# A change to a kernel

A Trainium2 kernel in Tile. Each change is traced through the code before it is run; then its result is given, and at the end why.

## The inputs

From the reference program:

~~~python
D_MODEL = 2048
BATCH = 1
SEQ = 256
DEPTH = 1
N_MEM = 256
HG_HEADS = 16
HG_KDIM = 128
HG_VDIM = 128
D_HG = HG_HEADS * HG_KDIM
D_HG_V = HG_HEADS * HG_VDIM
M2_HEADS = 32
M2_HEADDIM = 64
D_M2 = M2_HEADS * M2_HEADDIM
M2_GROUPS = 8
M2_DSTATE = 128
M2_CONV = 4
D_XBC = D_M2 + 2 * M2_GROUPS * M2_DSTATE
CHUNK = 64
XA_HEADS = 4
XA_HEADDIM = D_MODEL // XA_HEADS
D_FF = 5632
FFN_CONV = 3
NORM_EPS = 1e-6
M2_NORM_EPS = 1e-5
LB_FLOOR = 1e-30
IN_SPLITS = (D_HG, D_HG, D_HG_V, D_HG_V, D_M2, D_XBC, M2_HEADS, D_MODEL, D_MODEL)
N_IN = D_HG + D_HG + D_HG_V + D_HG_V + D_M2 + D_XBC + M2_HEADS + D_MODEL + D_MODEL
kernel_name = "hybrid_hgrn2_mamba2_gated_xattn_convglu"
_drawn_inputs = setup_inputs
def setup_inputs(seed: int = 0) -> dict:
    key = jax.random.key(seed)
    ks = jax.random.split(key, 32)
    L = DEPTH
    f32 = jnp.float32
    def nrm(k, shape, scale):
        return jax.random.normal(k, shape, f32) * scale
    dt0 = jnp.exp(jax.random.uniform(ks[8], (L, M2_HEADS), f32) * (math.log(0.1) - math.log(0.001))
                  + math.log(0.001))
    return {
        "x": nrm(ks[0], (BATCH, SEQ, D_MODEL), 1.0),
        "mem": nrm(ks[1], (BATCH, N_MEM, D_MODEL), 1.0),
        "mix_norm_g": 1.0 + nrm(ks[2], (L, D_MODEL), 0.02),
        "w_in": nrm(ks[3], (L, D_MODEL, N_IN), D_MODEL ** -0.5),
        "hg_lb_logits": 1.0 + nrm(ks[4], (L, D_HG), 0.3),
        "hg_norm_g": 1.0 + nrm(ks[5], (L, D_HG_V), 0.02),
        "m2_conv_w": nrm(ks[6], (L, M2_CONV, D_XBC), M2_CONV ** -0.5),
        "m2_conv_b": nrm(ks[7], (L, D_XBC), 0.02),
        "m2_dt_bias": dt0 + jnp.log(-jnp.expm1(-dt0)),
        "m2_A_log": jnp.log(jax.random.uniform(ks[9], (L, M2_HEADS), f32, 1.0, 16.0)),
        "m2_D": 1.0 + nrm(ks[10], (L, M2_HEADS), 0.1),
        "m2_norm_g": 1.0 + nrm(ks[11], (L, D_M2), 0.02),
        "w_branch_hg": nrm(ks[12], (L, D_HG_V, D_MODEL), D_HG_V ** -0.5),
        "w_branch_m2": nrm(ks[13], (L, D_M2, D_MODEL), D_M2 ** -0.5),
        "w_out": nrm(ks[14], (L, D_MODEL, D_MODEL), D_MODEL ** -0.5),
        "mem_norm_g": 1.0 + nrm(ks[15], (D_MODEL,), 0.02),
        "xa_norm_g": 1.0 + nrm(ks[16], (L, D_MODEL), 0.02),
        "xa_wq": nrm(ks[17], (L, D_MODEL, D_MODEL), D_MODEL ** -0.5),
        "xa_wkv": nrm(ks[18], (L, D_MODEL, 2 * D_MODEL), D_MODEL ** -0.5),
        "xa_wo": nrm(ks[19], (L, D_MODEL, D_MODEL), D_MODEL ** -0.5),
        "ffn_norm_g": 1.0 + nrm(ks[20], (L, D_MODEL), 0.02),
        "ffn_w_up": nrm(ks[21], (L, D_MODEL, 2 * D_FF), D_MODEL ** -0.5),
        "ffn_conv_w": nrm(ks[22], (L, FFN_CONV, D_FF), FFN_CONV ** -0.5),
        "ffn_conv_b": nrm(ks[23], (L, D_FF), 0.02),
        "ffn_w_down": nrm(ks[24], (L, D_FF, D_MODEL), D_FF ** -0.5),
        "final_norm_g": 1.0 + nrm(ks[25], (D_MODEL,), 0.02),
    }
def setup_inputs(seed=0):
    import zlib
    import numpy as np
    out = dict(_drawn_inputs(seed))
    spreads = {}
    factors = {'hg_norm_g': 5.746,
     'm2_conv_b': 4.096,
     'm2_norm_g': 6.069,
     'mem_norm_g': 8.0,
     'xa_norm_g': 8.0,
     'ffn_norm_g': 4.325,
     'ffn_conv_b': 6.233,
     'final_norm_g': 2.725}
    for name, (base, spread) in spreads.items():
        noise = np.random.default_rng([zlib.crc32(name.encode()), seed]).standard_normal(out[name].shape)
        drawn = base * np.exp(spread * noise) if base else spread * noise
        out[name] = __import__('jax').numpy.asarray(drawn.astype(out[name].dtype))
    for name, factor in factors.items():
        out[name] = (out[name] * factor).astype(out[name].dtype)
    return out
~~~

## The kernel

This version passes the check below. Parts that the changes do not touch are left out, as marked.

~~~python
from contextlib import ExitStack
import numpy as np
import concourse.bass as bass
import concourse.tile as tile
from concourse import mybir
from concourse._compat import with_exitstack
F32 = mybir.dt.float32
F32R = mybir.dt.float32r
I32 = mybir.dt.int32
U8 = mybir.dt.uint8
AF = mybir.ActivationFunctionType
ALU = mybir.AluOpType
AX = mybir.AxisListType
PSUM = bass.MemoryType.PSUM
DRAM = bass.MemoryType.DRAM
P = 128
T = 256
D = 2048
KD = D // P
FF = 5632
KF = FF // P
HEADS = 16
GROUPS = 8
EPS = 1e-6
M2_EPS = 1e-5
LN2 = 0.6931471805599453
LEVELS = (1, 2, 4, 8, 16, 32, 64)
PCOLS = {}
_off = 0
for _n, _w in (("mem_g", KD), ("mix_g", KD), ("xa_g", KD), ("ffn_g", KD),
               ("hg_g", KD), ("m2_g", KD), ("lb", KD), ("m2_cw", 128), ("m2_cb", 32),
               ("m2_d", KD), ("f_cw", KF * 3), ("f_cb", KF), ("dtb", 1), ("alog", 1)):
    PCOLS[_n] = (_off, _w)
    _off += _w
NPAR = _off
SMALL = 5
B = 32
NS = 6
NST = 7
def down_steps(half):
    rest = list(range(NST, KF // 2))
    if half:
        rest = rest[-4:] + rest[:-4]
    steps = []
    for s in range(NST):
        steps += [(False, rest.pop(0)) for _ in range(2 if s < NST - 1 else 1)] + [(True, s)]
    return steps + [(False, k) for k in rest]
MASKW = SMALL * B
CONSTW = P + T + P + B
@with_exitstack
def hybrid_trunk(ctx, tc, xT, memT, par, cst, msk, w_k0, w_ka, w_va, w_hg, w_hv, w_ghg, w_bhg, w_dt,
                 w_m2, w_gm2, w_bm2, w_out, w_q, w_o, w_up, w_dn, fin_g, outT):
    nc = tc.nc
    V, S, G, PE = nc.vector, nc.scalar, nc.gpsimd, nc.tensor
    cp = ctx.enter_context(tc.tile_pool(name="cp", bufs=1))
    dp = ctx.enter_context(tc.tile_pool(name="dp", bufs=1, space=DRAM))
    big = ctx.enter_context(tc.tile_pool(name="big", bufs=1))
    wp = ctx.enter_context(tc.tile_pool(name="wp", bufs=3))
    pj = ctx.enter_context(tc.tile_pool(name="pj", bufs=4, space=PSUM))
    pl = ctx.enter_context(tc.tile_pool(name="pl", bufs=2, space=PSUM))
    pm_ = ctx.enter_context(tc.tile_pool(name="pmisc", bufs=2, space=PSUM))
    pin = []
    def mm(*args, **kwargs):
        ins = PE.matmul(*args, **kwargs)
        if pin:
            tc.keep_in_program_order(ins)
# ... lines 67 to 76 left out
    NF = 2
# ... lines 78 to 88 left out
    sums = {len(order) - KF + KF // 2 * i + j for i in range(2)
            for j, (seven, _) in enumerate(down_steps(i)) if seven}
    AHEAD = 2
    WB = 5
    ready = []
    state = {"issued": 0, "used": 0}
    def halves(w, c, d):
        raw, cols, parts = w
        half = (cols // 256) * 128
        a, b = (0, half) if c < half else (half, cols)
        if c == a:
            hi = wp.tile([P, 1024], F32R, name="hi", bufs=WB)
            lo = wp.tile([P, 1024], F32R, name="lo", bufs=WB)
            parts.append((a, b, hi, lo))
        _, _, hi, lo = parts[-1]
        S.copy(out=hi[:, c - a:d - a], in_=raw[:, c:d])
        V.tensor_tensor(out=lo[:, c - a:d - a], in0=raw[:, c:d],
                        in1=hi[:, c - a:d - a].bitcast(F32), op=ALU.subtract)
    def fetch(pool=wp, name="raw", bufs=3):
        src = order[state["issued"]]
        state["issued"] += 1
        w = (pool.tile([P, 2048], F32, name=name, bufs=bufs), src.shape[1], [])
        return src, w
    def issue():
        seven = state["issued"] in sums
        src, w = fetch()
        cols = w[1]
        nc.sync.dma_start(out=w[0][:, 0:cols], in_=src)
        if seven:
            ready.append(seven_forms(w[0]))
            return
        half = (cols // 256) * 128
        halves(w, 0, half)
        halves(w, half, cols)
        ready.append(w[2])
    def seven_forms(raw):
        b11, b22, b12, b21 = [raw[:, 512 * i:512 * (i + 1)] for i in range(4)]
        forms = []
        def both(c, d):
            hi = wp.tile([P, 1024], F32R, name="hi", bufs=WB)
            lo = wp.tile([P, 1024], F32R, name="lo", bufs=WB)
            S.copy(out=hi[:, 0:d - c], in_=raw[:, c:d])
            V.tensor_tensor(out=lo[:, 0:d - c], in0=raw[:, c:d], in1=hi[:, 0:d - c].bitcast(F32),
                            op=ALU.subtract)
            forms.extend((hi[:, i:i + 512], lo[:, i:i + 512]) for i in range(0, d - c, 512))
        both(0, 1024)
        G.dma_start(out=b11, in_=b12, accum_op=ALU.add)
        G.dma_start(out=b12, in_=b22, accum_op=ALU.add)
        G.dma_start(out=b22, in_=b11, accum_op=ALU.add)
        both(0, 1024)
        both(1024, 2048)
        G.dma_start(out=b21, in_=b22, accum_op=ALU.add)
        both(1536, 2048)
        return forms
    background = []
    def step():
        pin.append(True)
        for gen in list(background):
            if next(gen, False) is False:
                background.remove(gen)
        pin.pop()
    def drain():
        while background:
            step()
    def pause(n):
        for _ in range(n):
            yield True
    def prefetch(ahead):
        while state["issued"] < min(state["used"] + ahead, len(order)):
            issue()
    def weights():
        step()
        prefetch(1 + AHEAD)
        state["used"] += 1
        parts = ready.pop(0)
        return parts if state["used"] - 1 in sums else viewer(parts)
    def viewer(parts):
        def view(j, width):
            for a, b, hi, lo in parts:
                if a <= j * width < b:
                    o = j * width - a
                    return hi[:, o:o + width], lo[:, o:o + width]
        return view
    def hl_run(ps, parts, first, last):
        n = len(parts) - 1
        for i, (wh, _, hl) in enumerate(parts):
            mm(ps, lhsT=wh, rhs=hl, start=first and i == 0, stop=False)
        for i, (_, wl, hl) in enumerate(parts):
            mm(ps[:, 0:T], lhsT=wl, rhs=hl[:, 0:T], start=False, stop=last and i == n)
    def mm_run(ps, w, items, first, last):
        hl_run(ps, [(*w(j, P), hl) for j, hl in items], first, last)
    def project(hl):
        w = weights()
        ps = pj.tile([P, 512], F32, name="proj")
        mm_run(ps, w, [(k, hl[:, k, :]) for k in range(KD)], True, True)
        return ps
    def project_tok(hl):
        ps = [pj.tile([P, 512], F32, name="proj") for _ in range(2)]
        for i in range(4):
            w = weights()
            for j in range(4):
                k = 4 * i + j
                wh, wl = w(j, 512)
                for g in range(2):
                    x1 = hl[:, k, g * P:(g + 1) * P]
                    x2 = hl[:, k, T + g * P:T + (g + 1) * P]
                    mm(ps[g], lhsT=x1, rhs=wh, start=(k == 0), stop=False)
                    mm(ps[g], lhsT=x1, rhs=wl, start=False, stop=False)
                    mm(ps[g], lhsT=x2, rhs=wh, start=False, stop=(k == KD - 1))
        return ps
    def join(pool, ps, out):
        tmp = pool.tile([P, T], F32, name="jt", bufs=2)
        S.copy(out=tmp, in_=ps[:, T:2 * T])
        V.tensor_tensor(out=out, in0=ps[:, 0:T], in1=tmp, op=ALU.add)
    def join_add(pool, ps, res, out):
        tmp = pool.tile([P, T], F32, name="jt", bufs=2)
        V.tensor_tensor(out=out, in0=ps[:, 0:T], in1=res, op=ALU.add)
        S.copy(out=tmp, in_=ps[:, T:2 * T])
        V.tensor_tensor(out=out, in0=out, in1=tmp, op=ALU.add)
    def split_scaled(dst, src, g):
        S.activation(out=dst[:, 0:T], in_=src, func=AF.Copy, scale=g)
        V.scalar_tensor_tensor(out=dst[:, T:2 * T], in0=src, scalar=g, in1=dst[:, 0:T].bitcast(F32),
                               op0=ALU.mult, op1=ALU.subtract)
    def split(dst, src):
        S.copy(out=dst[..., 0:T], in_=src)
        V.tensor_tensor(out=dst[..., T:2 * T], in0=src, in1=dst[..., 0:T].bitcast(F32), op=ALU.subtract)
    def rsqrt(out, ps, scale, eps_t):
        S.activation(out=out, in_=ps, func=AF.Ln, bias=eps_t, scale=scale)
        S.activation(out=out, in_=out, func=AF.Exp, scale=-0.5)
    def sumsq(pool, acc, src, first):
        if first:
            S.activation(out=acc, in_=src, func=AF.Square)
        else:
            sq = pool.tile([P, T], F32, name="sq", bufs=2)
            S.activation(out=sq, in_=src, func=AF.Square)
            V.tensor_tensor(out=acc, in0=acc, in1=sq, op=ALU.add)
    def row_rsqrt(pool, out, acc):
        ps = pm_.tile([P, 512], F32, name="misc")
        mm(ps[:, 0:T], lhsT=ones, rhs=acc, start=True, stop=True)
        rsqrt(out, ps[:, 0:T], 1.0 / D, eps_t)
    def col_rsqrt(out, acc):
        ps = pm_.tile([P, 512], F32, name="misc")
        for g in range(2):
            mm(ps[:, g:g + 1], lhsT=acc[:, g * P:(g + 1) * P], rhs=ones[:, 0:1],
                      start=True, stop=True)
        rsqrt(out, ps[:, 0:2], 1.0 / D, eps_t)
    s1 = big.tile([P, KD, 512], F32R, name="s1")
    s2 = big.tile([P, KD, 512], F32R, name="s2")
    par_t = cp.tile([P, NPAR], F32, name="par_t")
    cst_t = cp.tile([P, CONSTW], F32, name="cst_t")
    msk_t = cp.tile([P, MASKW], U8, name="msk_t")
    ones = cp.tile([P, P], F32, name="ones")
    eps_t = cp.tile([P, 1], F32, name="eps_t")
    eps2_t = cp.tile([P, 1], F32, name="eps2_t")
# ... lines 243 to 245 left out
    def pc(name, i=0, n=1):
        o, _ = PCOLS[name]
        return par_t[:, o + i:o + i + n]
    eye = cst_t[:, 0:P]
    smask = cst_t[:, P:P + T]
    tri = cst_t[:, P + T:P + T + P]
    eyeb = cst_t[:, P + T + P:CONSTW]
    kT_d = dp.tile([P, KD, T], F32, name="kT_d")
    h2_d = dp.tile([P, KD, T], F32, name="h2_d")
    cum_d = dp.tile([32, T], F32, name="cum_d")
    r_mc = cp.tile([P, 2], F32, name="r_mc")
    with tc.tile_pool(name="st", bufs=1) as st:
        mraw = st.tile([P, KD, T], F32, name="mraw")
        xraw = big.tile([P, KD, T], F32, name="h")
        mski = st.tile([P, MASKW], I32, name="mski")
        macc = st.tile([P, T], F32, name="macc")
        xacc = st.tile([P, T], F32, name="xacc")
        r_mb = st.tile([P, T], F32, name="r_mb")
        r_xb = st.tile([P, T], F32, name="r_xb")
        nc.scalar.dma_start(out=par_t[:, 0:7 * KD], in_=par[:, 0:7 * KD])
        nc.scalar.preload_act_table_set("natural_log_exp_and_others")
        wps = pm_.tile([P, 512], F32, name="misc")
        for _ in range(8):
            mm(wps[:, 0:P], lhsT=ones, rhs=ones, start=True, stop=True)
        pss = [pj.tile([P, 512], F32, name="proj") for _ in range(4)] \
            + [pl.tile([P, 512], F32, name="lev") for _ in range(NS - 4)]
        W = NS * P
        def first_block(k, raw):
            split_scaled(s1[:, k, :], mraw[:, k, :], pc("mem_g", k))
            hi = wp.tile([P, 1024], F32R, name="hi", bufs=WB)
            lo = wp.tile([P, 1024], F32R, name="lo", bufs=WB)
            for c, d in ((0, W // 2), (W // 2, W)) if k < 2 else ((0, W),):
                S.copy(out=hi[:, c:d], in_=raw[:, c:d])
                V.tensor_tensor(out=lo[:, c:d], in0=raw[:, c:d], in1=hi[:, c:d].bitcast(F32),
                                op=ALU.subtract)
            sumsq(st, macc, mraw[:, k, :], k == 0)
            return hi, lo
        def column(n, k):
            c = slice(n * P, (n + 1) * P)
            return parts[k][0][:, c], parts[k][1][:, c], s1[:, k, :]
        parts = {}
        for kk in range(KD // 2):
            raw = st.tile([P, 2 * W], F32, name="raw0", bufs=4)
            if kk == 0:
                for k in range(2):
                    nc.sync.dma_start(out=mraw[:, k, :], in_=memT[:, k, :])
                    nc.sync.dma_start(out=raw[:, k * W:(k + 1) * W],
                                      in_=w_k0[kk, :, k * W:(k + 1) * W])
            else:
                nc.sync.dma_start(out=mraw[:, 2 * kk:2 * kk + 2, :], in_=memT[:, 2 * kk:2 * kk + 2, :])
                nc.sync.dma_start(out=raw, in_=w_k0[kk])
            for i in range(2):
                k = 2 * kk + i
                parts[k] = first_block(k, raw[:, i * W:(i + 1) * W])
                if k < KD - 4:
                    cols = [column(n, k) for n in range(NS)]
                    for n, (wh, _, hl) in enumerate(cols):
                        mm(pss[n], lhsT=wh, rhs=hl, start=k == 0, stop=False)
                    for n, (_, wl, hl) in enumerate(cols):
                        mm(pss[n][:, 0:T], lhsT=wl, rhs=hl[:, 0:T], start=False, stop=False)
        for n in range(NS):
            hl_run(pss[n], [column(n, k) for k in range(KD - 4, KD)], False, True)
        prefetch(AHEAD)
        for n in range(KD):
            ps = pss[n] if n < len(pss) else project(s1)
            if n == 0:
                row_rsqrt(st, r_mb, macc)
                col_rsqrt(r_mc, macc)
            if n == 0:
                for k in range(0, KD, 4):
                    nc.sync.dma_start(out=xraw[:, k:k + 4, :], in_=xT[:, k:k + 4, :])
            if n == 8:
                nc.sync.dma_start(out=par_t[:, 7 * KD:NPAR], in_=par[:, 7 * KD:NPAR])
                nc.sync.dma_start(out=cst_t, in_=cst)
                nc.sync.dma_start(out=mski, in_=msk)
            if NS <= n < NS + 4:
                for k in range(4 * (n - NS), 4 * (n - NS) + 4):
# ... lines 323 to 325 left out
            if n >= 10:
                for k in range((n - 10) * KD // 6, (n - 9) * KD // 6):
                    u = st.tile([P, T], F32, name="u", bufs=2)
# ... lines 329 to 331 left out
            kt = st.tile([P, T], F32, name="kt", bufs=2)
# ... lines 333 to 335 left out
        V.tensor_copy(out=msk_t, in_=mski)
        lb = st.tile([P, 4, KD], F32, name="lb")
        V.tensor_tensor(out=lb[:, 0], in0=pc("lb", 0, KD), in1=pc("lb", 0, KD), op=ALU.subtract)
        S.activation(out=lb[:, 0], in_=lb[:, 0], func=AF.Exp)
        V.reciprocal(out=lb[:, 1], in_=lb[:, 0])
        V.tensor_tensor(out=lb[:, 0], in0=lb[:, 0], in1=lb[:, 1], op=ALU.mult)
        V.tensor_tensor(out=lb[:, 1], in0=lb[:, 0], in1=lb[:, 0], op=ALU.subtract)
        qsc = cp.tile([P, KD], F32, name="qsc")
        V.tensor_scalar(out=qsc, in0=lb[:, 1], scalar1=-(P ** -0.5), scalar2=P ** -0.5,
                        op0=ALU.mult, op1=ALU.add)
        V.tensor_scalar(out=lb[:, 2], in0=lb[:, 1], scalar1=1e-30, scalar2=2.0 ** 60,
                        op0=ALU.max, op1=ALU.mult)
        S.activation(out=lb[:, 3], in_=lb[:, 2], func=AF.Ln)
        lnl = cp.tile([P, KD], F32, name="lnl")
        nlnl = cp.tile([P, KD], F32, name="nlnl")
        V.tensor_scalar(out=lnl, in0=lb[:, 3], scalar1=-60.0 * LN2, scalar2=None, op0=ALU.add)
        V.tensor_scalar(out=nlnl, in0=lnl, scalar1=-1.0, scalar2=None, op0=ALU.mult)
    pm = big.tile([P, 2, D], F32, name="h")
    mx = ctx.enter_context(ExitStack())
    mp = mx.enter_context(tc.tile_pool(name="mp", bufs=1))
    ab = [mp.tile([P, 3 * P], F32, name=f"a{i}") for i in range(2)]
    for a in ab:
        G.memset(a, 0.0)
    ones_r = mp.tile([P, P], F32R, name="ones_r")
    V.tensor_copy(out=ones_r, in_=ones)
    def softplus_neg_abs(x, w, absolute=False):
        if not absolute:
            S.activation(out=w, in_=x, func=AF.Abs)
            x = w
        S.activation(out=w, in_=x, func=AF.Exp, scale=-1.0)
        S.activation(out=w, in_=w, func=AF.Ln, bias=1.0)
    def free(t, off, dims):
        return bass.AP(t.tensor, t.offset + off, [list(t.ap[0])] + [list(d) for d in dims])
    vtok = {}
    def hg_project(h):
        if h % 4 == 0:
            ps = project_tok(s2)
            v = mp.tile([P, 2, 512], F32, name="vc", bufs=2)
# ... lines 374 to 377 left out
        kq = mp.tile([P, 2, T], F32, name="kq", bufs=2)
        zz = mp.tile([P, 2, T], F32, name="sz", bufs=2)
        ps = project(s2)
        tmp = mp.tile([P, T], F32, name="jt", bufs=2)
        S.activation(out=tmp, in_=ps[:, T:2 * T], func=AF.Copy, scale=qsc[:, h:h + 1])
        V.scalar_tensor_tensor(out=kq[:, 1, :], in0=ps[:, 0:T], scalar=qsc[:, h:h + 1], in1=tmp,
                               op0=ALU.mult, op1=ALU.add)
# ... lines 385 to 389 left out
    def hg_scan(h, kq, zz, v):
        hv = (h % 4) * P
        w = mp.tile([P, 3, T], F32, name="w", bufs=1)
        S.activation(out=w[:, 0:2, :], in_=zz, func=AF.Abs)
        S.activation(out=w[:, 2, :], in_=zz[:, 0, :], func=AF.Abs, bias=nlnl[:, h:h + 1])
        softplus_neg_abs(w, w, absolute=True)
        lf = mp.tile([P, T], F32, name="lf", bufs=1)
        V.tensor_scalar(out=lf, in0=zz[:, 0, :], scalar1=lnl[:, h:h + 1], scalar2=0.0,
                        op0=ALU.max, op1=ALU.min)
        V.tensor_tensor(out=lf, in0=lf, in1=w[:, 0, :], op=ALU.subtract)
        V.tensor_tensor(out=lf, in0=lf, in1=w[:, 2, :], op=ALU.add)
        bb = mp.tile([P, 2, T], F32, name="bb", bufs=1)
        V.tensor_tensor_scan(out=bb[:, 1, :], data0=smask, data1=lf, initial=0.0,
                             op0=ALU.mult, op1=ALU.add)
        S.mul(out=bb[:, 0, :], in_=bb[:, 1, :], mul=-1.0)
        t = mp.tile([P, T], F32, name="t", bufs=1)
        V.scalar_tensor_tensor(out=t, in0=zz[:, 0, :], scalar=0.0, in1=w[:, 0, :],
                               op0=ALU.max, op1=ALU.add)
        S.activation(out=kq[:, 0, :], in_=t, func=AF.Exp, scale=-1.0)
        so = mp.tile([P, T], F32, name="ho", bufs=4)
        V.scalar_tensor_tensor(out=so, in0=zz[:, 1, :], scalar=0.0, in1=w[:, 1, :],
                               op0=ALU.min, op1=ALU.subtract)
        S.activation(out=so, in_=so, func=AF.Exp)
        ql = mp.tile([P, T // B, B + B // 2], F32, name="ql", bufs=1)
        q1 = ql[:, :, B:B + B // 2]
        S.copy(out=ql[:, :, 0:B], in_=kq[:, 1, :].rearrange("p (b t) -> p b t", t=B))
        S.activation(out=q1, in_=free(lf, 1, [(B, T // B), (2, B // 2)]), func=AF.Exp)
        e = [mp.tile([P, 3, T], F32, name=f"e{j}", bufs=1) for j in range(2)]
# ... lines 418 to 426 left out
        ec = mp.tile([P, T], F32, name="ec", bufs=1)
        S.activation(out=ec[:, 0:P], in_=bb[:, 0, 0:P], func=AF.Exp, bias=bb[:, 1, P - 1:P])
        S.activation(out=ec[:, P:T], in_=bb[:, 1, P:T], func=AF.Exp)
        yield True
        V.tensor_tensor(out=q1, in0=q1, in1=free(kq, T + 1, [(B, T // B), (2, B // 2)]), op=ALU.mult)
# ... lines 432 to 437 left out
        V.tensor_tensor(out=ecv, in0=ecv, in1=free(kq, 0, [(T + P, 2), (1, P)]), op=ALU.mult)
        yield from pause(2)
        a = ab[h % 2]
        lp = pl.tile([P, 512], F32, name="lev")
        ep = pl.tile([P, 512], F32, name="lev")
# ... lines 443 to 467 left out
        S.copy(out=a[:, P:2 * P], in_=ep[:, 0:P])
        sm = mp.tile([P, 2, B], F32, name="sm", bufs=1)
        l0 = lp[:, 0:2 * W1].rearrange("p (g t) -> p g t", g=2)
        V.tensor_tensor(out=sm, in0=l0[:, :, 0:B], in1=free(eyeb, 0, [(0, 2), (1, B)]), op=ALU.mult)
        V.copy_predicated(out=sm[:, :, 1:B:2], mask=free(msk_t, 1, [(0, 2), (2, B // 2)]),
                          data=l0[:, :, B:W1])
# ... lines 474 to 489 left out
        ps = pm_.tile([P, 512], F32, name="misc")
        mm(ps[:, 0:T], lhsT=v[:, 0, hv:hv + P], rhs=a[:, 0:T], start=True, stop=False)
        mm(ps[:, P:T], lhsT=v[:, 1, hv:hv + P], rhs=a[:, T:3 * P], start=False, stop=True)
        V.tensor_tensor(out=so, in0=ps[:, 0:T], in1=so, op=ALU.mult)
        sq = mp.tile([P, T], F32, name="sq", bufs=1)
        S.activation(out=sq, in_=so, func=AF.Square)
        sqs = mp.tile([P, 2 * T], F32R, name="sqs", bufs=1)
        split(sqs, sq)
        yield from pause(gap)
        ps = pm_.tile([P, 512], F32, name="misc")
# ... lines 500 to 502 left out
        r = mp.tile([P, T], F32, name="r", bufs=1)
        rsqrt(r, ps[:, 0:T], 1.0 / P, eps_t)
        V.scalar_tensor_tensor(out=so, in0=so, scalar=pc("hg_g", h), in1=r,
                               op0=ALU.mult, op1=ALU.mult)
        split(yh[:, h, :], so)
    yh = big.tile([P, KD, 512], F32R, name="s1")
    for h in range(HEADS):
        background.append(hg_scan(h, *hg_project(h)))
    dt_tok = cp.tile([P, 2, 32], F32, name="dt_tok")
    cum_tok = cp.tile([P, 2, 32], F32, name="cum_tok")
    def m2_dt():
        ps = project(s2)
        raw = mp.tile([P, T], F32, name="t", bufs=1)
        join(mp, ps, raw)
        V.tensor_scalar(out=raw[0:32], in0=raw[0:32], scalar1=pc("dtb")[0:32], scalar2=None,
                        op0=ALU.add)
        w = mp.tile([P, T], F32, name="lf", bufs=1)
        softplus_neg_abs(raw[0:32], w[0:32])
        V.scalar_tensor_tensor(out=raw[0:32], in0=raw[0:32], scalar=0.0, in1=w[0:32],
                               op0=ALU.max, op1=ALU.add)
        an = mp.tile([P, 1], F32, name="sq", bufs=1)
        S.activation(out=an[0:32], in_=pc("alog")[0:32], func=AF.Exp)
        V.tensor_scalar(out=w[0:32], in0=raw[0:32], scalar1=an[0:32], scalar2=-1.0,
                        op0=ALU.mult, op1=ALU.mult)
        one = mp.tile([P, T], F32, name="ec", bufs=1)
        V.memset(one[0:32], 1.0)
        cum = mp.tile([P, T], F32, name="ho", bufs=4)
        V.tensor_tensor_scan(out=cum[0:32], data0=one[0:32], data1=w[0:32], initial=0.0,
                             op0=ALU.mult, op1=ALU.add)
        nc.sync.dma_start(out=cum_d, in_=cum[0:32])
        ps = pm_.tile([P, 512], F32, name="misc")
# ... lines 534 to 537 left out
        V.tensor_copy(out=dt_tok, in_=ps[:, 0:64].rearrange("p (g h) -> p g h", g=2))
        V.tensor_copy(out=cum_tok, in_=ps[:, 64:128].rearrange("p (g h) -> p g h", g=2))
    def m2_chunk(g, i):
        return 2 * g + i if i < 2 else (16 + g if i == 2 else 24 + g)
    def m2_project(g):
        sz = mp.tile([P, 6, T], F32, name="sz", bufs=2)
        cb = mp.tile([P, 4, T], F32, name="vc", bufs=2)
        nc.sync.dma_start(out=cb, in_=cum_d[4 * g:4 * g + 4, :].partition_broadcast(P))
        for i in range(4):
            c = m2_chunk(g, i)
            ps = project(s2)
            raw = mp.tile([P, T], F32, name="t", bufs=1)
# ... lines 550 to 561 left out
    def m2_scan(g, sz, cb):
        S.activation(out=sz, in_=sz, func=AF.Silu)
        lm = [mp.tile([P, 2, 3 * P], F32, name=f"e{j}", bufs=1) for j in range(2)]
# ... lines 565 to 576 left out
        ps = pm_.tile([P, 512], F32, name="misc")
# ... lines 578 to 580 left out
        own = [(2 * P, 2), (1, P)]
        V.tensor_tensor(out=free(cbm, 0, own), in0=free(ps, 0, own),
                        in1=free(tri, 0, [(0, 2), (1, P)]), op=ALU.mult)
        S.copy(out=cbm[:, P:T], in_=ps[:, P:T])
# ... lines 585 to 587 left out
        tp = pl.tile([P, 512], F32, name="lev")
# ... lines 589 to 592 left out
        xd = mp.tile([P, 2, T], F32, name="bb", bufs=1)
        V.tensor_tensor(out=xd.rearrange("p q (h c) -> p q h c", c=64),
                        in0=tp.rearrange("p (q h c) -> p q h c", q=2, c=64),
                        in1=free(dt_tok, 4 * g, [(32, 2), (1, 4), (0, 64)]), op=ALU.mult)
        yield True
        yp = pm_.tile([P, 512], F32, name="misc")
# ... lines 599 to 605 left out
        y = mp.tile([P, 2, T], F32, name="kq", bufs=2)
# ... lines 607 to 609 left out
        V.tensor_tensor(out=y, in0=y, in1=sz[:, 4:6, :], op=ALU.mult)
        sq = mp.tile([P, 2, T], F32, name="bb", bufs=1)
        S.activation(out=sq, in_=y, func=AF.Square)
        V.tensor_tensor(out=sq[:, 0, :], in0=sq[:, 0, :], in1=sq[:, 1, :], op=ALU.add)
# ... lines 614 to 616 left out
        ps = pm_.tile([P, 512], F32, name="misc")
        mm(ps[:, 0:T], lhsT=ones, rhs=sq[:, 0, :], start=True, stop=True)
        r = mp.tile([P, T], F32, name="r", bufs=1)
# ... lines 620 to 624 left out
    def gate():
        ps = project_tok(s2)
        sg = mp.tile([P, 2, 512], F32, name="sz", bufs=2)
        for g in range(2):
            S.activation(out=sg[:, g, :], in_=ps[g], func=AF.Sigmoid)
        return sg
    m2_dt()
    scan = m2_scan(0, *m2_project(0))
    for c in range(4):
        sg = gate()
        if c == 3:
            background.append(scan)
        ps = project_tok(yh)
        for g in range(2):
            V.tensor_tensor(out=pm[:, g, c * 512:(c + 1) * 512], in0=ps[g], in1=sg[:, g, :], op=ALU.mult)
    ym = big.tile([P, KD, 512], F32R, name="s1")
    for g in range(1, GROUPS):
        background.append(m2_scan(g, *m2_project(g)))
    def turn(c):
        for j in range(2):
            tp = pl.tile([P, 512], F32, name="lev")
            for i in range(2):
                for g in range(2):
                    n = 4 * c + 2 * j + i
                    ins = PE.transpose(tp[:, i * T + g * P:i * T + (g + 1) * P],
                                       pm[:, g, n * P:(n + 1) * P], eye)
                    tc.keep_in_program_order(ins)
            split(mg[:, 4 * c + 2 * j:4 * c + 2 * j + 2, :], tp.rearrange("p (n t) -> p n t", n=2))
    def turn_later(c, steps):
        yield from pause(steps)
        turn(c)
    sgs = [gate() for c in range(NF)]
    for c in range(4):
        if c == 2:
            mg = big.tile([P, KD, 512], F32R, name="s2")
            background.append(turn_later(0, 2))
        elif c == 3:
            background += [turn_later(1, 1), turn_later(2, 2)]
        ps = project_tok(ym)
        sg = sgs[c]
        for g in range(2):
            V.tensor_tensor(out=sg[:, g, :], in0=ps[g], in1=sg[:, g, :], op=ALU.mult)
            o = pm[:, g, c * 512:(c + 1) * 512]
            V.tensor_tensor(out=o, in0=o, in1=sg[:, g, :], op=ALU.add)
        if c + NF < 4:
            sgs.append(gate())
    drain()
    background.append(turn_later(3, 1))
    mx.close()
    xp = ctx.enter_context(ExitStack())
    ap = xp.enter_context(tc.tile_pool(name="ap", bufs=1))
    h1 = big.tile([P, KD, T], F32, name="h")
    u2 = big.tile([P, KD, 512], F32R, name="s1")
    acc = ap.tile([P, T], F32, name="acc", bufs=1)
    pss = [pj.tile([P, 512], F32, name="proj") for _ in range(4)]
# ... lines 680 to 685 left out
    for n in range(KD):
        if n % 2 == 0:
            xr = ap.tile([P, 2, T], F32, name="xr", bufs=2)
            nc.sync.dma_start(out=xr, in_=xT[:, n:n + 2, :])
        ps = pss[n] if n < 4 else project(mg)
        join_add(ap, ps, xr[:, n % 2, :], h1[:, n, :])
        split_scaled(u2[:, n, :], h1[:, n, :], pc("xa_g", n))
        sumsq(ap, acc, h1[:, n, :], n == 0)
    r_qc = ap.tile([P, 2], F32, name="r_qc")
    col_rsqrt(r_qc, acc)
    qs_c = ap.tile([P, 2], F32, name="qs_c")
    V.tensor_scalar(out=qs_c, in0=r_qc, scalar1=512.0 ** -0.5, scalar2=None, op0=ALU.mult)
    m2s = big.tile([P, KD, 512], F32R, name="s2")
    pTs = []
    def attend(h, qT, kT):
        yield True
        prs = []
        for g in range(2):
            ps = pm_.tile([P, 512], F32, name="misc")
            hl_run(ps, [(qT[:, c, g * P:(g + 1) * P], qT[:, c, T + g * P:T + (g + 1) * P],
                         kT[:, c, :]) for c in range(4)], True, True)
            pr = ap.tile([P, T], F32, name="pr", bufs=2)
            join(ap, ps, pr)
            mxv = ap.tile([P, 4], F32, name="mxv", bufs=2)
# ... lines 710 to 715 left out
            V.tensor_scalar(out=pr, in0=pr, scalar1=mxv[:, 3:4], scalar2=None, op0=ALU.mult)
            prs.append(pr)
        yield True
        pT = ap.tile([P, 2, 512], F32R, name="pT", bufs=4)
        for g in range(2):
            tp = pl.tile([P, 512], F32, name="lev")
            for m in range(2):
                PE.transpose(tp[:, m * P:(m + 1) * P], prs[g][:, m * P:(m + 1) * P], eye)
            tv = tp[:, 0:T].rearrange("p (m t) -> p m t", m=2)
            hi = pT[:, :, g * P:(g + 1) * P]
            S.copy(out=hi, in_=tv)
            V.tensor_tensor(out=pT[:, :, T + g * P:T + (g + 1) * P], in0=tv, in1=hi.bitcast(F32),
                            op=ALU.subtract)
        pTs.append(pT)
    def weigh(h, v):
        for c in range(4):
            cs = slice(c * P, (c + 1) * P)
            ps = pm_.tile([P, 512], F32, name="misc")
            hl_run(ps, [(v[:, 2 * m, cs], v[:, 2 * m + 1, cs], pTs[h][:, m, :]) for m in range(2)],
                   True, True)
            o = ap.tile([P, T], F32, name="o", bufs=2)
            join(ap, ps, o)
            split(oh[:, 4 * h + c, :], o)
            if c == 1:
                yield True
    for h in range(4):
        kr = ap.tile([P, 4, T], F32, name="kr", bufs=1)
        nc.sync.dma_start(out=kr, in_=kT_d[:, 4 * h:4 * h + 4, :])
        kT = ap.tile([P, 4, 512], F32R, name="kH", bufs=2)
        S.copy(out=kT[:, :, 0:T], in_=kr)
        V.tensor_tensor(out=kT[:, :, T:2 * T], in0=kr, in1=kT[:, :, 0:T].bitcast(F32),
                        op=ALU.subtract)
        qT = ap.tile([P, 4, 512], F32R, name="qT", bufs=1)
        for c in range(4):
            k = 4 * h + c
            if c % 2 == 0:
                mr = ap.tile([P, 2, T], F32, name="xr", bufs=2)
                nc.sync.dma_start(out=mr, in_=memT[:, k:k + 2, :])
            ps = project(u2)
            q = ap.tile([P, T], F32, name="o", bufs=2)
            join(ap, ps, q)
            split(qT[:, c, :], q)
            split_scaled(m2s[:, k, :], mr[:, c % 2, :], pc("mem_g", k))
        background.append(attend(h, qT, kT))
    oh = big.tile([P, KD, 512], F32R, name="s1")
    for h in range(4):
        ps = project_tok(m2s)
        v = ap.tile([P, 4, 512], F32R, name="kH", bufs=2)
        for m in range(2):
            r = r_mc[:, m:m + 1]
            S.activation(out=v[:, 2 * m, :], in_=ps[m], func=AF.Copy, scale=r)
            V.scalar_tensor_tensor(out=v[:, 2 * m + 1, :], in0=ps[m], scalar=r,
                                   in1=v[:, 2 * m, :].bitcast(F32), op0=ALU.mult, op1=ALU.subtract)
        background.append(weigh(h, v))
    drain()
    u3 = big.tile([P, KD, 512], F32R, name="s2")
    acc = ap.tile([P, T], F32, name="acc", bufs=1)
    for n in range(KD):
        ps = project(oh)
        join_add(ap, ps, h1[:, n, :], h1[:, n, :])
        nc.sync.dma_start(out=h2_d[:, n, :], in_=h1[:, n, :])
        split_scaled(u3[:, n, :], h1[:, n, :], pc("ffn_g", n))
        sumsq(ap, acc, h1[:, n, :], n == 0)
    r_f = cp.tile([P, T], F32, name="r_f")
    row_rsqrt(ap, r_f, acc)
    xp.close()
    fp = ctx.enter_context(tc.tile_pool(name="fp", bufs=1))
    ha = fp.tile([P, KF - 24, 512], F32R, name="ha")
    hb = big.tile([P, 8, 512], F32R, name="h")
    hc = big.tile([P, KD, 512], F32R, name="s1")
# ... lines 786 to 788 left out
    fu = fx.enter_context(tc.tile_pool(name="fu", bufs=1))
    for c in range(KF):
        ps = project(u3)
        g = fu.tile([P, T], F32, name="g", bufs=1)
        join(fu, ps, g)
        V.tensor_tensor(out=g, in0=g, in1=r_f, op=ALU.mult)
        gc = fu.tile([P, T], F32, name="gc", bufs=2)
        S.activation(out=gc, in_=g, func=AF.Identity, bias=pc("f_cb", c), scale=pc("f_cw", 3 * c + 2))
        for s in range(1, 3):
            V.scalar_tensor_tensor(out=gc[:, s:T], in0=g[:, 0:T - s],
                                   scalar=pc("f_cw", 3 * c + 2 - s), in1=gc[:, s:T],
                                   op0=ALU.mult, op1=ALU.add)
        S.activation(out=gc, in_=gc, func=AF.Gelu)
        V.tensor_tensor(out=gc, in0=gc, in1=r_f, op=ALU.mult)
        ps = project(u3)
        up = fu.tile([P, T], F32, name="up", bufs=1)
        join(fu, ps, up)
        V.tensor_tensor(out=gc, in0=gc, in1=up, op=ALU.mult)
        split(hid[c], gc)
    fx.close()
    fd = ctx.enter_context(tc.tile_pool(name="fd", bufs=1))
    xs = big.tile([P, NST, 3, 256], F32R, name="s2")
    def inputs(k, g):
        return hid[k][:, g * P:(g + 1) * P], hid[k][:, T + g * P:T + (g + 1) * P]
    def input_forms(s):
        k = 2 * s
        tmp = fd.tile([P, 4, 512], F32, name="c")
        a, d = ha[:, k:k + 2, 0:T], ha[:, k:k + 2, T:2 * T]
        V.tensor_tensor(out=tmp[:, 0:2, 0:T], in0=a.bitcast(F32), in1=d.bitcast(F32), op=ALU.add)
        a11, a21, a12, a22 = [tmp[:, i, j * P:(j + 1) * P] for i in range(2) for j in range(2)]
        y1, x2, x4, y3 = [tmp[:, 2, j * P:(j + 1) * P] for j in range(4)]
        for out, p, q in ((y1, a21, a22), (x2, a11, y1), (x4, a12, x2), (y3, a21, a11)):
            V.tensor_tensor(out=out, in0=p, in1=q, op=ALU.subtract)
        three = tmp[:, 2, 0:3 * P].rearrange("p (j t) -> p j t", j=3)
        S.copy(out=xs[:, s, :, 0:P], in_=three)
        V.tensor_tensor(out=xs[:, s, :, P:2 * P], in0=three, in1=xs[:, s, :, 0:P].bitcast(F32),
                        op=ALU.subtract)
        S.copy(out=ha[:, k, P:T], in_=y3)
        V.tensor_tensor(out=ha[:, k, T + P:2 * T], in0=y3, in1=ha[:, k, P:T].bitcast(F32),
                        op=ALU.subtract)
    def mm_tok(ps, x, w, start=False, stop=False):
        mm(ps, lhsT=x[0], rhs=w[0], start=start, stop=False)
        mm(ps, lhsT=x[0], rhs=w[1], start=False, stop=False)
        mm(ps, lhsT=x[1], rhs=w[0], start=False, stop=stop)
    rows = outT.rearrange("(g p) c -> p g c", p=P)
    ss = fd.tile([P, 2, 4], F32, name="ss")
    cs, gr = [], []
    for i in range(2):
        steps = down_steps(i)
        acc = [pj.tile([P, 512], F32, name="proj") for _ in range(4)]
        own = [pl.tile([P, 512], F32, name="lev") for _ in range(2)] \
            + [pm_.tile([P, 512], F32, name="misc") for _ in range(2)]
        if i:
            acc, own = own, acc
        gr.append(fd.tile([P, 1024], F32, name="gr"))
        nc.sync.dma_start(out=gr[i], in_=fin_g[i:i + 1, :].partition_broadcast(P))
        for j, (seven, q) in enumerate(steps):
            last = i == 1 and j >= len(steps) - 2
            if i == 0:
                for s in range(NST):
                    if j == 3 * s:
                        input_forms(s)
            w = weights()
            if last and j < len(steps) - 1:
                held = w, q
            elif last:
                for b in range(4):
                    for x, p in (held, (w, q)):
                        for k in range(2):
                            mm_tok(acc[b], inputs(2 * p + k, b // 2), x(2 * k + b % 2, 512),
                                   stop=p == q and k == 1)
            elif seven:
                y1, x2, x4 = [(xs[:, q, n, 0:P], xs[:, q, n, P:2 * P]) for n in range(3)]
                a11, y3 = inputs(2 * q, 0), inputs(2 * q, 1)
                a12, a22 = inputs(2 * q + 1, 0), inputs(2 * q + 1, 1)
                one = dict(start=q == 0, stop=q == NST - 1)
                mm_tok(own[0], a11, w[0], **one)
                mm_tok(acc[1], x4, w[1])
                mm_tok(own[1], y1, w[2], **one)
                mm_tok(own[2], x2, w[3], **one)
                mm_tok(own[3], y3, w[4], **one)
                mm_tok(acc[0], a12, w[5])
                mm_tok(acc[2], a22, w[6])
            else:
                for k in range(2):
                    for b in range(4):
                        mm_tok(acc[b], inputs(2 * q + k, b // 2), w(2 * k + b % 2, 512),
                               start=j == 0 and k == 0, stop=j == len(steps) - 1 and k == 1)
            if j % 4 == 0 and j < 16:
                hr = fd.tile([P, 2, T], F32, name="hr")
                nc.sync.dma_start(out=hr, in_=h2_d[:, 8 * i + j // 2:8 * i + j // 2 + 2, :])
                for n in (j // 2, j // 2 + 1):
                    for g in range(2):
                        o = n % 4 * P
                        mm(acc[2 * g + n // 4][:, o:o + P], lhsT=hr[:, n % 2, g * P:(g + 1) * P],
                           rhs=eye, start=False, stop=False)
            if seven and q == NST - 1:
                c = fd.tile([P, 4, 512], F32, name="c") if i == 0 else \
                    big.tile([P, 4, 512], F32, name="h")
                cs.append(c)
                if i == 0:
                    with tc.tile_critical():
                        nc.scalar.preload_act_table_set("natural_log_exp_and_others")
                        S.copy(out=c[:, 0, :], in_=own[0])
                else:
                    S.copy(out=c[:, 0, :], in_=own[0])
                V.tensor_tensor(out=c[:, 2, :], in0=own[2], in1=c[:, 0, :], op=ALU.subtract)
                V.tensor_tensor(out=c[:, 1, :], in0=own[1], in1=c[:, 2, :], op=ALU.add)
                V.tensor_tensor(out=c[:, 2, :], in0=own[3], in1=c[:, 2, :], op=ALU.add)
                V.tensor_tensor(out=c[:, 3, :], in0=own[1], in1=c[:, 2, :], op=ALU.add)
        for b in range(4):
            g, n = b // 2, b % 2
            V.tensor_tensor(out=c[:, b, :], in0=acc[b], in1=c[:, b, :],
                            op=ALU.subtract if b == 2 else ALU.add)
            S.activation(out=acc[b], in_=c[:, b, :], func=AF.Square,
                         accum_out=ss[:, g, 2 * i + n:2 * i + n + 1])
            V.tensor_tensor(out=c[:, b, :], in0=c[:, b, :], in1=gr[i][:, n * 512:n * 512 + 512],
                            op=ALU.mult)
            if i == 1 and n == 1:
                r = fd.tile([P, 2], F32, name="r", bufs=2)
                V.tensor_reduce(out=r[:, 0:1], in_=ss[:, g, :], axis=AX.X, op=ALU.add)
                rsqrt(r[:, 1:2], r[:, 0:1], 1.0 / D, eps_t)
                one, two = cs[0][:, 2 * g:2 * g + 2, :], c[:, 2 * g:2 * g + 2, :]
                V.tensor_scalar(out=two[:, 0, :], in0=two[:, 0, :], scalar1=r[:, 1:2], scalar2=None,
                                op0=ALU.mult)
                nc.sync.dma_start(out=rows[:, g, 1024:1536], in_=two[:, 0, :])
                S.activation(out=two[:, 1, :], in_=two[:, 1, :], func=AF.Copy, scale=r[:, 1:2])
                nc.scalar.dma_start(out=rows[:, g, 1536:2048], in_=two[:, 1, :])
                V.tensor_scalar(out=one, in0=one, scalar1=r[:, 1:2], scalar2=None, op0=ALU.mult)
                nc.sync.dma_start(out=rows[:, g, 0:1024].rearrange("p (n c) -> p n c", n=2), in_=one)
def _cols(w):
    k, n = w.shape
    return np.ascontiguousarray(
        w.reshape(k // P, P, n // P, P).transpose(2, 1, 0, 3)).reshape(n // P, P, k)
def _toks(w):
    k, n = w.shape
    return np.ascontiguousarray(
        w.reshape(4, k // (4 * P), P, n // 512, 512).transpose(3, 0, 2, 1, 4)
    ).reshape(n // 512, 4, P, 2048)
def _vec(v):
    return np.asarray(v).reshape(-1, P).T
def _tokens(x):
    return np.ascontiguousarray(np.asarray(x).reshape(T, KD, P).transpose(2, 1, 0))
def _layout(inp):
    f = np.float32
    w_in = inp["w_in"][0]
    cut = lambda a, n: w_in[:, a:a + n]
    hg = np.stack([_cols(cut(0, 2048)), _cols(cut(2048, 2048)), _cols(cut(6144, 2048))], 1)
    z = _cols(cut(8192, 2048)).reshape(GROUPS, 2, P, 2048)
    xs = _cols(cut(10240, 2048)).reshape(GROUPS, 2, P, 2048)
    b = _cols(cut(12288, 1024))[:, None]
    c = _cols(cut(13312, 1024))[:, None]
    dt = np.zeros((D, P), f)
    dt[:, :32] = cut(14336, 32)
    wkv = inp["xa_wkv"][0]
    ka = _cols(wkv[:, :D])
    k0 = ka[:NS].reshape(NS, P, KD // 2, 2, P).transpose(2, 1, 3, 0, 4)
    up = _cols(inp["ffn_w_up"][0])
    out = _cols(inp["w_out"][0])
    out[:4] = out[:4].reshape(2, 2, P, 2, 1024).transpose(3, 0, 2, 1, 4).reshape(4, P, 2048)
    dn = inp["ffn_w_down"][0].reshape(KF // 2, 2, P, 2, 2, 512).transpose(3, 0, 1, 4, 2, 5)
    dn = np.stack([np.stack([dn[i, q][[0, 1, 0, 1], [0, 1, 1, 0]] if seven else
                             dn[i, q].reshape(4, P, 512) for seven, q in down_steps(i)])
                   for i in range(2)])
    par = np.zeros((P, NPAR), f)
    def put(name, a):
        o, w = PCOLS[name]
        par[:a.shape[0], o:o + w] = a
    put("mix_g", _vec(inp["mix_norm_g"][0]))
    put("mem_g", _vec(inp["mem_norm_g"]))
    put("xa_g", _vec(inp["xa_norm_g"][0]))
    put("ffn_g", _vec(inp["ffn_norm_g"][0]))
    put("hg_g", _vec(inp["hg_norm_g"][0]))
    put("m2_g", _vec(inp["m2_norm_g"][0]))
    put("lb", _vec(inp["hg_lb_logits"][0]))
    put("m2_cw", inp["m2_conv_w"][0].T.reshape(32, P, 4).transpose(1, 0, 2).reshape(P, 128))
    put("m2_cb", _vec(inp["m2_conv_b"][0]))
    put("m2_d", _vec(np.repeat(inp["m2_D"][0], 64)))
    put("f_cw", inp["ffn_conv_w"][0].T.reshape(KF, P, 3).transpose(1, 0, 2).reshape(P, KF * 3))
    put("f_cb", _vec(inp["ffn_conv_b"][0]))
    put("dtb", inp["m2_dt_bias"][0].reshape(32, 1))
    put("alog", inp["m2_A_log"][0].reshape(32, 1))
    i = np.arange(P)
    cst = np.zeros((P, CONSTW), f)
    cst[:, 0:P] = np.eye(P, dtype=f)
    cst[:, P:P + T] = 1.0
    cst[:, P + P] = 0.0
    tri = (i[:, None] <= i[None, :]).astype(f)
    cst[:, P + T:P + T + P] = tri
    cst[:, P + T + P:] = np.tile(np.eye(B, dtype=f), (P // B, 1))
    s, t = (i % B)[:, None], np.arange(B)[None, :]
    msk = np.concatenate([(s // (2 * w) == t // (2 * w)) & (s % (2 * w) < w) & (t % (2 * w) >= w)
                          for w in LEVELS[:SMALL]], 1).astype(np.int32)
    return {
        "xT": _tokens(inp["x"]), "memT": _tokens(inp["mem"]), "par": par, "cst": cst, "msk": msk,
        "w_k0": np.ascontiguousarray(k0).reshape(KD // 2, P, 2 * NS * P), "w_ka": ka[NS:], "w_va": _toks(wkv[:, D:]),
        "w_hg": hg, "w_hv": _toks(cut(4096, 2048)), "w_ghg": _toks(cut(14368, 2048)),
        "w_bhg": _toks(inp["w_branch_hg"][0]), "w_dt": _cols(dt),
        "w_m2": np.concatenate([xs, b, c, z], 1), "w_gm2": _toks(cut(16416, 2048)),
        "w_bm2": _toks(inp["w_branch_m2"][0]), "w_out": out,
        "w_q": _cols(inp["xa_wq"][0]), "w_o": _cols(inp["xa_wo"][0]),
        "w_up": np.stack([up[:KF], up[KF:]], 1),
        "w_dn": np.ascontiguousarray(dn.transpose(0, 1, 3, 2, 4)).reshape(2, KF // 2, P, 2048),
        "fin_g": np.asarray(inp["final_norm_g"], f).reshape(2, 1024),
    }
def kernel(**inputs):
    import concourse.bacc as _bacc
    from concourse.bass_utils import run_bass_kernel_spmd as _run
    arrays = _layout({k: np.asarray(v) for k, v in inputs.items()})
    nc = _bacc.Bacc("TRN2", target_bir_lowering=False, num_devices=1)
    args, feed = [], {}
    for name, a in arrays.items():
        feed[f"in_{name}"] = np.ascontiguousarray(a)
        args.append(nc.dram_tensor(f"in_{name}", a.shape, mybir.dt.from_np(a.dtype),
                                   kind="ExternalInput").ap())
    out = nc.dram_tensor("out", (T, D), F32, kind="ExternalOutput").ap()
    with tile.TileContext(nc) as tc:
        hybrid_trunk(tc, *args, out)
    r = _run(nc, [feed], core_ids=[0])
    return np.asarray(r.results[0]["out"]).reshape(1, T, D)
~~~

## The check

Each version is built for the chip and then run in the instruction-level simulator with its race detector on. The run must end, and the outputs must be finite and agree with the reference within bounds. A version can fail by a data race, a semaphore race, a deadlock, NaN or inf, wrong values, a read of memory that it has not written, or a refusal by the build. The simulator fills memory that was never written with NaN and refuses most reads of bytes that still belong to an earlier tile. Tile gives a tile its slot at its first write; tiles of one tag take their slots in the order in which the code first writes them, while other ready work may be reordered; a deadlock over slots is found when the kernel is built.

## Change 1, to the kernel above

~~~diff
--- before.py
+++ after.py
@@ -36,14 +36,14 @@
 SMALL = 5
 B = 32
 NS = 6
-NST = 7
+NST = 8
 def down_steps(half):
     rest = list(range(NST, KF // 2))
     if half:
         rest = rest[-4:] + rest[:-4]
     steps = []
-    for s in range(NST):
-        steps += [(False, rest.pop(0)) for _ in range(2 if s < NST - 1 else 1)] + [(True, s)]
+    for s, ordinary in enumerate((2, 2, 2, 1, 2, 1, 1, 1)):
+        steps += [(False, rest.pop(0)) for _ in range(ordinary)] + [(True, s)]
     return steps + [(False, k) for k in rest]
 MASKW = SMALL * B
 CONSTW = P + T + P + B
@@ -113,33 +113,38 @@
         seven = state["issued"] in sums
         src, w = fetch()
         cols = w[1]
+        if seven:
+            ready.append(seven_forms(src, w[0]))
+            return
         nc.sync.dma_start(out=w[0][:, 0:cols], in_=src)
-        if seven:
-            ready.append(seven_forms(w[0]))
-            return
         half = (cols // 256) * 128
         halves(w, 0, half)
         halves(w, half, cols)
         ready.append(w[2])
-    def seven_forms(raw):
-        b11, b22, b12, b21 = [raw[:, 512 * i:512 * (i + 1)] for i in range(4)]
-        forms = []
-        def both(c, d):
+    extra = []
+    def seven_forms(src, raw):
+        b11 = extra[0]
+        extra.append(extra.pop(0))
+        nc.sync.dma_start(out=raw[:, 0:1536], in_=src[:, 0:1536])
+        nc.sync.dma_start(out=raw[:, 1536:2048], in_=src[:, 0:512])
+        nc.sync.dma_start(out=b11, in_=src[:, 1536:2048])
+        G.dma_start(out=raw[:, 0:512], in_=src[:, 1536:2048], accum_op=ALU.add)
+        G.dma_start(out=raw[:, 1536:2048], in_=src[:, 512:1024], accum_op=ALU.add)
+        def both(part):
+            cols = part.shape[-1]
             hi = wp.tile([P, 1024], F32R, name="hi", bufs=WB)
             lo = wp.tile([P, 1024], F32R, name="lo", bufs=WB)
-            S.copy(out=hi[:, 0:d - c], in_=raw[:, c:d])
-            V.tensor_tensor(out=lo[:, 0:d - c], in0=raw[:, c:d], in1=hi[:, 0:d - c].bitcast(F32),
+            S.copy(out=hi[:, 0:cols], in_=part)
+            V.tensor_tensor(out=lo[:, 0:cols], in0=part, in1=hi[:, 0:cols].bitcast(F32),
                             op=ALU.subtract)
-            forms.extend((hi[:, i:i + 512], lo[:, i:i + 512]) for i in range(0, d - c, 512))
-        both(0, 1024)
-        G.dma_start(out=b11, in_=b12, accum_op=ALU.add)
-        G.dma_start(out=b12, in_=b22, accum_op=ALU.add)
-        G.dma_start(out=b22, in_=b11, accum_op=ALU.add)
-        both(0, 1024)
-        both(1024, 2048)
-        G.dma_start(out=b21, in_=b22, accum_op=ALU.add)
-        both(1536, 2048)
-        return forms
+            return [(hi[:, i:i + 512], lo[:, i:i + 512]) for i in range(0, cols, 512)]
+        b11, = both(b11)
+        t1, b22 = both(raw[:, 0:1024])
+        V.tensor_tensor(out=raw[:, 512:1024], in0=raw[:, 0:512], in1=raw[:, 512:1024], op=ALU.add)
+        b21, t3 = both(raw[:, 1024:2048])
+        V.tensor_tensor(out=raw[:, 1024:1536], in0=raw[:, 512:1024], in1=raw[:, 1024:1536], op=ALU.add)
+        t2, t4 = both(raw[:, 512:1536])
+        return [b11, b22, t1, t2, t3, b21, t4]
     background = []
     def step():
         pin.append(True)
@@ -807,7 +812,9 @@
         split(hid[c], gc)
     fx.close()
     fd = ctx.enter_context(tc.tile_pool(name="fd", bufs=1))
-    xs = big.tile([P, NST, 3, 256], F32R, name="s2")
+    s2 = big.tile([P, KD, 512], F32R, name="s2")
+    xs = s2.rearrange("p n c -> p (n c)")[:, 0:NST * 768].rearrange("p (s n c) -> p s n c", s=NST, n=3)
+    extra.extend(s2[:, KD - 1 - n, :].bitcast(F32) for n in range(3))
     def inputs(k, g):
         return hid[k][:, g * P:(g + 1) * P], hid[k][:, T + g * P:T + (g + 1) * P]
     def input_forms(s):
@@ -863,11 +870,11 @@
                 a12, a22 = inputs(2 * q + 1, 0), inputs(2 * q + 1, 1)
                 one = dict(start=q == 0, stop=q == NST - 1)
                 mm_tok(own[0], a11, w[0], **one)
+                mm_tok(own[1], y1, w[2], **one)
                 mm_tok(acc[1], x4, w[1])
-                mm_tok(own[1], y1, w[2], **one)
+                mm_tok(acc[0], a12, w[5])
+                mm_tok(own[3], y3, w[4], **one)
                 mm_tok(own[2], x2, w[3], **one)
-                mm_tok(own[3], y3, w[4], **one)
-                mm_tok(acc[0], a12, w[5])
                 mm_tok(acc[2], a22, w[6])
             else:
                 for k in range(2):
@@ -947,7 +954,7 @@
     out = _cols(inp["w_out"][0])
     out[:4] = out[:4].reshape(2, 2, P, 2, 1024).transpose(3, 0, 2, 1, 4).reshape(4, P, 2048)
     dn = inp["ffn_w_down"][0].reshape(KF // 2, 2, P, 2, 2, 512).transpose(3, 0, 1, 4, 2, 5)
-    dn = np.stack([np.stack([dn[i, q][[0, 1, 0, 1], [0, 1, 1, 0]] if seven else
+    dn = np.stack([np.stack([dn[i, q][[0, 1, 1, 0], [1, 1, 0, 0]] if seven else
                              dn[i, q].reshape(4, P, 512) for seven, q in down_steps(i)])
                    for i in range(2)])
     par = np.zeros((P, NPAR), f)
~~~

### Trace

1. The diff, hunk by hunk.
- `NST` 7 to 8; `down_steps` takes counts (2,2,2,1,2,1,1,1). Touches `sums`, `w_dn` order and both halves.
- `issue`/`seven_forms`: now takes `src`; three sync DMAs, two accumulating DMAs with DRAM sources, two Vector adds, `b11` in a rotating `extra` buffer. Tags `raw`, `hi`, `lo`.
- `xs` becomes a view of the [P, 16, 512] tile `s2`; three rows of it go to `extra`.
- Seven-product matmuls reordered; PSUM `own`, `acc`.
- `_layout`: block order of seven steps in `w_dn`.

2. Schedule lengths. `rest` is 8..21, 14 entries. The counts sum to 12, so 12 + 8 + 2 left over = 22 = `KF // 2`. In half 1, `rest` becomes 18..21, 8..17, and the two left are 16, 17, both ordinary, so the `last` branch (j = 20, 21) meets two ordinary steps. The stack in `_layout` has equal shapes. This closes.

3. Positions of the seven steps: s=0 after two ordinary at j=2; s=1 at 5; s=2 at 8; s=3 at 10; s=4 at 13; s=5 at 15; s=6 at 17; s=7 at 19. The old code had 2, 5, 8, 11, 14, 17, 19.

4. Block order. Index [[0,1,1,0],[1,1,0,0]] gives src = b12, b22, b21, b11. After the loads raw = b12, b22, b21, b12 and the extra row = b11. The accumulations make raw[0:512] = b12+b11 = t1 and raw[1536:2048] = b12+b22 = t3. The first Vector add gives t2 = t1+b22, the second t4 = t2+b21. The list [b11, b22, t1, t2, t3, b21, t4] has the old meanings: formerly t1 = b11+b12, t3 = b12+b22, t2 = b22+t1, t4 = b21+t2. The algebra agrees.

5. Are the new DMAs legal and ordered? The accumulating ones are issued from `G`; the Trainium skill's DMA page allows accumulate only there, and warns that an accumulate beside another access of the same bytes loses writes unless the earlier completion is awaited. Each goes onto a range of `raw` just loaded by sync, an overlap in a tracked tile, so Tile puts the wait in. Source and destination are both fp32, no cast. In the Vector adds the output coincides exactly with one input, all in SBUF. No fault.

6. Is `extra` filled before the first use? `weights()` at index u issues through u+2. The last up-projection is index len-45, so it issues through len-43. The first seven step is len-44+2 = len-42, issued by `weights()` at j=0, after `extra.extend`. `extra[0]` exists.

7. Do `extra` and `xs` overlap? `xs` takes 8*768 = 6144 elements, rows 0 to 11 of `s2`. `extra` is rows 15, 14, 13. Disjoint. The tile is 16*512*4 = 32 KiB per partition, the same as the earlier `u3` under tag `s2`, so that tag does not grow. Rebinding `s2` comes after every `project(s2)` and `gate()` call.

8. Slots of `hi`/`lo`, WB=5. An ordinary step takes 2 pairs, a seven step 4 (b11; t1,b22; b21,t3; t2,t4). At j=15 the outstanding steps are 15 (4), 16 (2), 17 (4). The sixth pair waits for the first release from step 15's matmuls. Those matmuls need only step 15's pairs, already written, plus input forms whose Scalar copies are written before `weights()`. The first pair (b11) is read only by the first matmul group, the second pair by `w[1]` and `w[2]`. No cycle at this point.

9. Who writes `xs` for each q? The only writer is `input_forms(s)`: `S.copy(out=xs[:, s, :, 0:P], in_=three)` and the subtract into `xs[:, s, :, P:2 * P]`. It is called in half 0 under `if j == 3 * s`, which the diff leaves alone. Calls fall at j = 0, 3, 6, 9, 12, 15, 18, 21.

10. Against step 3: s=0, 0 before 2; s=1, 3 before 5; s=2, 6 before 8; s=3, 9 before 10; s=4, 12 before 13; s=5, both at j=15, where `input_forms` stands before `weights()` and the matmuls. s=6: written at j=18, read at j=17. s=7: written at j=21, read at j=19. Could an early call exist elsewhere? `for s in range(NST)` with that test is the only caller, and each s meets it once.

11. What is read at j=17? `y1, x2, x4 = [(xs[:, q, n, 0:P], ...)]` with q=6 is elements 4608 to 5375 of `s2`, rows 9 and 10. Within this tile, only `xs` s=0..5 (elements 0 to 4607) and the three `extra` rows have been written by then. So `mm_tok(own[1], y1, w[2])` reads bytes last written as `u3`, the earlier tile in that slot. Might reordering repair it? No: `mm` is traced before the write, so Tile records the later write as a write after read and holds it back. There is also no earlier write of those bytes for the matmul to wait for.

12. At the same step `inputs(12, 1)` should supply y3, which `input_forms(6)` places in `ha[:, 12, P:T]`; at j=17 it still holds the original hidden values. That alone would be a wrong value, but finite. q=7 repeats both faults at j=19. In half 1 all forms are present.

13. The matmul reorder: each `own` bank still has start at q=0 and stop at q=7, and `acc` opened at j=0, so flags and banks are unaffected.

14. Weighing. The new weight path, block order, placement and slot ring close. The fault certain on every schedule is the read of `xs[:, 6]` at half 0, j=17, one step before its only writer. The simulator should refuse it as bytes belonging to an earlier tile, ahead of any output comparison. The stale `ha` operand ranks second, as wrong values never reached. The forecast is failure by reading memory this tile has not written.

Verdict before the run: it reads memory that it has not written, or goes out of bounds (chance of passing: 3 in 100).

### Result

The version deadlocked.

~~~text
DeadlockException: Deadlock detected!
Tile c_20219 (needed by I-20220, InstTensorTensor from kernel.py::824) is waiting for a slot of tag 'c' (without tag= or offset=, a tile's tag is its name) of pool 'fd' (bufs=1); all of that tag's slots are held by c_20176.
Tile hi_21048 (needed by I-21050, InstTensorCopy from kernel.py::104) is waiting for a slot of tag 'hi' (without tag= or offset=, a tile's tag is its name) of pool 'wp' (bufs=5); all of that tag's slots are held by hi_20977, hi_20982, hi_20987, hi_21014, hi_21018.
If the tiles on a line above must be live at the same time, raise bufs= for their tag or give some of them another tag.
  line 1012, in kernel: with tile.TileContext(nc) as tc:
~~~

## Trying a fix

Steps 9 and 10 found it: `input_forms(7)` at j=21 follows its j=19 use. Its `tmp`, c_20219, awaits c_20176, the half-0 result kept in `cs` until half 1 ends; half 1's q=7 matmuls need that `xs`, so they keep `hi` slots that hi_21048 needs.

~~~diff
--- before.py
+++ after.py
@@ -854,5 +854,5 @@
             if i == 0:
                 for s in range(NST):
-                    if j == 3 * s:
+                    if j == steps.index((True, s)) - 2:
                         input_forms(s)
             w = weights()
~~~

The calls fall at j = 0, 3, 6, 8, 11, 13, 15, 17, two steps before each use and before that step's weights are issued. All eight `tmp` tiles then precede the result tile in the one `c` slot, so the cycle goes, and steps 11 and 12's stale reads with it. No space is added. The remaining risk is a fault in the new accumulating loads or the `extra` rows, which the build error hid. Chance of passing: 80 in 100.

The patched version was refused by the build.

~~~text
DOES NOT COMPILE: [INTERNAL_ERROR] [NCC_INLA001] Unhandled exception with message: === BIR verification failed ===
Reason: Instruction output is consumed by FP32r matmult I-19425 but is not rounded to FP32r
Instruction: I-19327
Opcode: DMACopy
Instruction Source: (DMACopy: I-19327)Source Kernel "kernel:"File "kernel.py",line 130
Output index: 0
Argument AP:
Access Pattern: [[8192,128],[1,512]]
Offset: 7680
Memory Location: {s2_19302}@SB<0,55840>(128x32768)#Internal DebugInfo: <s2_19302||[128, 16, 512]>
[cut]
~~~

### A second try, on top of the first

The first fault is gone: no deadlock is reported, and a refusal that it hid now shows. The message, cut at its end, names DMACopy I-19327, whose output AP [[8192,128],[1,512]] at offset 7680 = 15 * 512 is row 15 of `s2_19302`. That is `extra[0]`, filled by `nc.sync.dma_start(out=b11, ...)`. The change cut `xs` and `extra` from that one F32R tile. The `xs` operands lie in rows 0 to 11, yet the verifier counts the DMA's output as consumed by FP32r matmul I-19425, so it evidently judges the memory location whole; `.bitcast(F32)` rounds nothing. The repair can give `b11` an F32 tile that no FP32r matmul reads. The `raw` ring is such memory at no extra space; the `hi` and `lo` tiles are F32R.

~~~diff
--- before.py
+++ after.py
@@ -122,8 +122,6 @@
         halves(w, half, cols)
         ready.append(w[2])
-    extra = []
     def seven_forms(src, raw):
-        b11 = extra[0]
-        extra.append(extra.pop(0))
+        b11 = wp.tile([P, 512], F32, name="raw", bufs=3)
         nc.sync.dma_start(out=raw[:, 0:1536], in_=src[:, 0:1536])
         nc.sync.dma_start(out=raw[:, 1536:2048], in_=src[:, 0:512])
@@ -815,5 +813,4 @@
     s2 = big.tile([P, KD, 512], F32R, name="s2")
     xs = s2.rearrange("p n c -> p (n c)")[:, 0:NST * 768].rearrange("p (s n c) -> p s n c", s=NST, n=3)
-    extra.extend(s2[:, KD - 1 - n, :].bitcast(F32) for n in range(3))
     def inputs(k, g):
         return hid[k][:, g * P:(g + 1) * P], hid[k][:, T + g * P:T + (g + 1) * P]
~~~

Every DMA in `seven_forms` now writes F32 tiles read only by Scalar, Vector and other DMAs; `s2` keeps only rounded `xs` writes. A seven step takes two of the three `raw` slots. No two seven steps are adjacent, so its tiles wait only for splits of a step at least two earlier, and no cycle is seen. The slots keep their size. A race or wrong value hidden by the refusal remains possible. Chance of passing: 83 in 100.

The patched version passed the check.

The run confirms that both refusals are gone and that the outputs hold; the patched version was not run on a chip. The patch cures the slot cycle and, for the check, the rounding refusal. It gives up the rotating `extra` rows: `b11` takes one of the three `raw` slots, which leaves fewer for loads ahead. Rows 12 to 15 of `s2` are now unused and could be trimmed. Neither edit of the second try ran alone.

## Why change 1 failed

A tile that must wait for a slot cannot be written until a holder of its tag is released, and if every holder of the tag has a last reader that depends on that write, the cycle closes. The message gives the first half of the rule, the code the second. With NST = 7 the last `input_forms` call fell at j=18, ahead of the result tile at j=19.

The second rule comes from the build: what a DMA from a kernel input, such as the load into `b11`, writes to a tensor read by FP32r matmuls must be rounded to FP32r. The refusal came although the DMA's row and the `xs` rows are disjoint, so separate rows of one tile were no protection. Before the change `xs` was a tile of its own, written in F32R, and the loads went into `raw`, in F32.

On a chip. The build stops while the instructions are being ordered, so no program exists and nothing reaches a chip.

The trace in hindsight. Step 10 had the deciding numbers, "s=7: written at j=21, read at j=19", but followed only `xs`. No step visited tag `c`. Step 8 checked slots for `hi` and `lo` alone, at j=15, so its "No cycle at this point" left the other ring unexamined. Listing `tmp` beside the result tile of the same name, in a pool with `bufs=1`, and following `cs[0]` to the end of half 1 would have shown the cycle.

Step 12's "In half 1 all forms are present" is false: the form for s=7 can never be written. Step 14's "The new weight path, block order, placement and slot ring close" is false too: the build refuses the load into `b11`, and `hi` stands in the reported cycle. The step also ranked a simulator refusal first, although a slot deadlock stops the build before any simulation.

The reads before writes of steps 11 and 12 are real in the code but were not run. The patched version lacks them: its calls for s=6 and s=7, at j=15 and j=17, precede the reads at j=17 and j=19.

Step 7's "Disjoint" is right about the bytes, but it did not ask whether a plain DMA may write any part of an F32R tile that feeds matmuls. Step 5 asked whether the new DMAs are legal, and its "No fault" is false: it judged the accumulating loads and passed over the plain load into `b11`.

To carry over. When a change adds or moves tiles of a tag, list every tile of that tag in code order and check that its `bufs` slots can never all be held by tiles whose release depends on a later tile of the same tag. Recompute the producer's schedule against the moved consumer steps as well. Keep unrounded data, such as a plain DMA's, out of a tile whose other rows feed F32R matmuls; a bitcast view does not separate them.
